# A change to a kernel

A Trainium2 kernel in Tile. Each change is traced through the code before it is run; then its result is given, and at the end why.

## The inputs

From the reference program:

~~~python
D_MODEL = 1024
BATCH = 1
SEQ = 1024
DEPTH = 1
CHUNK = 64
N_META = 16
N_HEADS = 8
HEAD_DIM = 64
V_HEAD_DIM = 2 * HEAD_DIM
ATT_QK = N_HEADS * 2 * HEAD_DIM
ATT_V = N_HEADS * V_HEAD_DIM
CONV_CH = D_MODEL
CONV_K = 31
D_FF = 2816
FFN_CONV_K = 3
QB = 128
NEG_INF = -1e30
IN_COLS = 2 * ATT_QK + ATT_V + 2 * CONV_CH + 2 * D_MODEL
kernel_name = "hybrid_diffattn_conformer_conv_stream_block"
_drawn_inputs = setup_inputs
def setup_inputs(seed: int = 0) -> dict:
    key = jax.random.key(seed)
    ks = jax.random.split(key, 24)
    f32 = jnp.float32
    nrm = lambda k, shape, scale: (jax.random.normal(k, shape, f32) * scale)
    gain = lambda k, shape: 1.0 + 0.05 * jax.random.normal(k, shape, f32)
    L = DEPTH
    return {
        "x": nrm(ks[0], (BATCH, SEQ, D_MODEL), 1.0),
        "meta_tokens": nrm(ks[1], (N_META, D_MODEL), 0.5),
        "norm_mix_w": gain(ks[2], (L, D_MODEL)),
        "w_in": nrm(ks[3], (L, D_MODEL, IN_COLS), D_MODEL ** -0.5),
        "lambda_q1": nrm(ks[4], (L, HEAD_DIM), 0.1),
        "lambda_k1": nrm(ks[5], (L, HEAD_DIM), 0.1),
        "lambda_q2": nrm(ks[6], (L, HEAD_DIM), 0.1),
        "lambda_k2": nrm(ks[7], (L, HEAD_DIM), 0.1),
        "subln_w": gain(ks[8], (L, V_HEAD_DIM)),
        "conv_dw_w": nrm(ks[9], (L, CONV_K, CONV_CH), CONV_K ** -0.5),
        "conv_dw_b": nrm(ks[10], (L, CONV_CH), 0.02),
        "conv_ln_w": gain(ks[11], (L, CONV_CH)),
        "conv_ln_b": nrm(ks[12], (L, CONV_CH), 0.02),
        "w_conv_out": nrm(ks[13], (L, CONV_CH, D_MODEL), CONV_CH ** -0.5),
        "w_out": nrm(ks[14], (L, D_MODEL, D_MODEL), D_MODEL ** -0.5),
        "norm_ffn_w": gain(ks[15], (L, D_MODEL)),
        "w_up": nrm(ks[16], (L, D_MODEL, 2 * D_FF), D_MODEL ** -0.5),
        "ffn_dw_w": nrm(ks[17], (L, FFN_CONV_K, 2 * D_FF), FFN_CONV_K ** -0.5),
        "ffn_dw_b": nrm(ks[18], (L, 2 * D_FF), 0.02),
        "w_down": nrm(ks[19], (L, D_FF, D_MODEL), D_FF ** -0.5),
        "norm_final_w": gain(ks[20], (D_MODEL,)),
    }
def setup_inputs(seed=0):
    import zlib
    import numpy as np
    out = dict(_drawn_inputs(seed))
    spreads = {}
    factors = {'lambda_k1': 4.194,
     'lambda_q2': 4.465,
     'conv_dw_b': 4.839,
     'conv_ln_w': 2.966,
     'conv_ln_b': 8.0,
     'ffn_dw_b': 4.263,
     'subln_w': 3.628,
     'norm_ffn_w': 2.941}
    for name, (base, spread) in spreads.items():
        noise = np.random.default_rng([zlib.crc32(name.encode()), seed]).standard_normal(out[name].shape)
        drawn = base * np.exp(spread * noise) if base else spread * noise
        out[name] = __import__('jax').numpy.asarray(drawn.astype(out[name].dtype))
    for name, factor in factors.items():
        out[name] = (out[name] * factor).astype(out[name].dtype)
    return out
~~~

## The kernel

This version passes the check below. Parts that the changes do not touch are left out, as marked.

~~~python
from contextlib import ExitStack
from functools import partial
import concourse.bass as bass
import concourse.tile as tile
from concourse import mybir
from concourse._compat import with_exitstack
from concourse.masks import make_identity
F32 = mybir.dt.float32
F32R = mybir.dt.float32r
AF = mybir.ActivationFunctionType
ALU = mybir.AluOpType
AX = mybir.AxisListType
PSUM = bass.MemoryType.PSUM
DRAM = bass.MemoryType.DRAM
P = 128
D = 1024
KT = 8
WARM = 18
T = 1040
NM = 16
T0 = 14
TN = T - T0
S = 1024
H = 8
HD = 64
CK = 31
FT = 22
LAMBDA_INIT = 0.2
CH_ALL = [(0, 348), (348, 346), (694, 346)]
# ... lines 30 to 45 stand in the diff
DIRECT = 2
W_LATER = 300
GROUPS = [3, 4, 4]
AHEAD, BEFORE = 5, 3
@with_exitstack
def trunk_kernel(
    ctx: ExitStack,
    tc: tile.TileContext,
    x: bass.AP,
    xT: bass.AP,
    w_in: bass.AP,
# ... lines 57 to 66 left out
):
    nc = tc.nc
    cpool = ctx.enter_context(tc.tile_pool(name="cpool", bufs=1, reuse_waits="tile"))
    wpool = ctx.enter_context(tc.tile_pool(name="wpool", bufs=1, reuse_waits="tile"))
    dpool = ctx.enter_context(tc.tile_pool(name="dpool", bufs=1, space=DRAM))
    def const(shape, name, dt=F32):
        return cpool.tile(shape, dt, tag=name, name=name)
    u_d = [dpool.tile([P, T], F32, tag=f"u_d{i}", name=f"u_d{i}") for i in range(H)]
    b12_d = [dpool.tile([P, KT // 2, T // 2], F32, tag=f"b12_d{i}", name=f"b12_d{i}") for i in range(2)]
    st_d = dpool.tile([P, TN], F32, tag="st_d", name="st_d")
    conv_d = [dpool.tile([P, TN], F32, tag=f"conv_d{i}", name=f"conv_d{i}") for i in range(H)]
    sga_d = [dpool.tile([P, TN], F32, tag=f"sga_d{i}", name=f"sga_d{i}") for i in range(H)]
    h_d = [dpool.tile([P, S], F32, tag=f"h_d{i}", name=f"h_d{i}") for i in range(KT)]
    a_d = [dpool.tile([P, S], F32, tag=f"a_d{i}", name=f"a_d{i}") for i in range(FT)]
    matt_d = [dpool.tile([P, S], F32, tag=f"matt_d{i}", name=f"matt_d{i}") for i in range(H)]
    sgc_d = [dpool.tile([P, TN], F32, tag=f"sgc_d{i}", name=f"sgc_d{i}") for i in range(H)]
# ... lines 83 to 85 left out
    nc.scalar.copy(ones_r, ones)
    ident = const([P, P], "ident")
    make_identity(nc, ident)
# ... lines 89 to 94 left out
    def load_w(src, later):
        raw = wpool.tile([P, KT * P], F32, tag="wraw", name="wraw", bufs=2)
        nc.sync.dma_start(raw, src)
        hi = wpool.tile([P, KT, P], F32R, tag="whi", name="whi", bufs=3)
        lo = wpool.tile([P, KT, P], F32R, tag="wlo", name="wlo", bufs=3)
        rv = raw.rearrange("p (k c) -> p k c", k=KT)
        tc.cur_priority += later
        nc.scalar.copy(hi, rv)
        nc.vector.tensor_tensor(out=lo, in0=rv, in1=hi.bitcast(F32), op=ALU.subtract)
        tc.cur_priority -= later
        return hi, lo
    class Weights:
        def __init__(self, srcs):
            self.srcs, self.ready, self.later = list(srcs), [], W_LATER
# ... lines 109 to 114 stand in the diff
            w = self.ready.pop(0)
            while self.srcs and len(self.ready) < 2:
                self.ahead()
            return w
    def mm3(ps, lh, ll, rh, rl, start, stop, on=False):
        nc.tensor.matmul(ps, lh, rh, start=start, stop=False, skip_group_check=on)
        nc.tensor.matmul(ps, lh, rl, start=False, stop=False, skip_group_check=on)
        nc.tensor.matmul(ps, ll, rh, start=False, stop=stop, skip_group_check=on)
    def proj(ps, w, xh, xl, o, n):
        for _ in projg(ps, w, xh, xl, o, n):
            pass
    def projg(ps, w, xh, xl, o, n):
        for k in range(KT):
            lo = xl[k] if isinstance(xl, list) else xl[:, k, :]
            mm3(ps, w[0][:, k, :], w[1][:, k, :], xh[:, k, o:o + n], lo[:, o:o + n],
                k == 0, k == KT - 1)
            if k % 2 and k < KT - 1:
                yield
    def rstd(dst, src, eps, n):
        nc.scalar.activation(dst, src, AF.Ln, bias=eps, scale=1.0 / n)
        nc.scalar.activation(dst, dst, AF.Exp, scale=-0.5)
    pa = ctx.enter_context(ExitStack())
    xnp = pa.enter_context(tc.tile_pool(name="xnp", bufs=1, side="right", reuse_waits="tile"))
    p1 = ctx.enter_context(ExitStack())
    ps_1 = p1.enter_context(tc.tile_pool(name="ps_1", bufs=4, space=PSUM))
    xh = xnp.tile([P, KT, T], F32R, tag="xh", name="xh")
    xl = xnp.tile([P, KT, T], F32R, tag="xl", name="xl")
    KH, HT, NH = KT // 2, T // 2, T // 4
    def quarter(f, t):
        return [x[:, KH * f:KH * f + KH, HT * t:HT * t + HT] for x in (xh, xl)]
# ... lines 145 to 147 left out
    def split(hi, lo, src):
        nc.scalar.copy(hi, src)
        nc.vector.tensor_tensor(out=lo, in0=src, in1=hi.bitcast(F32), op=ALU.subtract)
    def move(dst, src):
        nc.sync.dma_start(dst.bitcast(F32), src.bitcast(F32))
    warm = two("warm")
    for _ in range(WARM):
        nc.tensor.matmul(warm[:, 0, 0:P], ones, ones, start=True, stop=True)
    gate_tiles = [(40 + i, sga_d[i]) for i in range(H)] + [(48 + i, sgc_d[i]) for i in range(H)]
    weights = Weights([w_in[t] for t, _ in gate_tiles[:FIRST]])
# ... lines 158 to 161 left out
    taps = xnp.tile([P, KT, CK], F32, tag="taps", name="taps")
    tab = xnp.tile([P, KT, CK // 2 + 1], F32, tag="tab", name="tab")
    qm = xnp.tile([P, H, NM], F32, tag="qm", name="qm")
    km = xnp.tile([P, H, NM], F32, tag="km", name="km")
    vm = xnp.tile([P, H, NM], F32, tag="vm", name="vm")
    def gate(bank, w, dst, at):
        for c, (o, n) in enumerate(CH_OUT):
            ps = bank("ps_g")
            yield from projg(ps[:, :n], w, xh, xl, o, n)
            tg = tanhs[:, (at + c) % 2, :n]
            nc.scalar.activation(tg, ps[:, :n], AF.Tanh, scale=0.5)
            nc.sync.dma_start(dst[:, o - T0:o - T0 + n], tg)
# ... lines 174 to 180 stand in the diff
            for gi, (o, n) in enumerate(((0, 384), (384, 384), (768, 272))):
                tiles = []
                for t in range(o, o + n, P):
                    r = min(P, T - t)
                    xt = toks.tile([P, D], F32, tag="xt", name="xt", bufs=9)
                    nc.sync.dma_start(xt[:r], x[t:t + r, :])
                    tiles.append((t, r, xt))
                if gi == 0:
                    for _ in range(2):
                        weights.ahead()
                for t, r, xt in tiles:
                    c = rt[:r, t // P:t // P + 1]
                    nc.scalar.activation(toks.tile([P, D], F32, tag="sq", name="sq", bufs=3)[:r], xt[:r], AF.Square, accum_out=c)
                    nc.gpsimd.tensor_scalar(c, c, 1.0 / D, 1e-6, op0=ALU.mult, op1=ALU.add)
                    nc.gpsimd.tensor_tensor(out=c, in0=c, in1=half[:r], op=ALU.pow)
                    nc.vector.tensor_scalar(xt[:r], xt[:r], c, None, op0=ALU.mult)
                for k in range(KT):
                    if k % 2 == 0:
                        ps = two("ps_x")
                    xn = ps[:, k % 2, :]
                    for t, r, xt in tiles:
                        nc.tensor.transpose(xn[:, t - o:t - o + r], xt[:r, P * k:P * k + P], ident[:r, :r])
                    xn = xn[:, :n]
                    nw = pv[:, k:k + 1]
# ... lines 205 to 211 stand in the diff
        for part, d in zip(b12, b12_d):
            move(d, part)
        for i, (_, dst) in enumerate(gate_tiles[:FIRST]):
            for _ in gate(lambda name: two(name)[:, 0, :], weights(), dst, i):
# ... lines 216 to 222 stand in the diff
                    split(t[0][:, k], t[1][:, k], x_)
                else:
                    t4.append(x_)
        for k, x_ in enumerate(t4):
            split(b12[0][:, k], b12[1][:, k], x_)
        t4 = b12
    norm_ffn, norm_fin, ln_w, ln_b, dw_b = (pv[:, 8 * i:8 * i + 8] for i in range(1, 6))
    nc.sync.dma_start(taps, dww)
    nc.vector.tensor_scalar(taps, taps, 0.5, None, op0=ALU.mult)
    nc.vector.tensor_tensor(out=tab[:, :, 0:CK // 2], in0=taps[:, :, 0:CK - 1:2], in1=taps[:, :, 1:CK:2], op=ALU.add)
    nc.vector.tensor_copy(tab[:, :, CK // 2:], taps[:, :, CK - 1:CK])
# ... lines 234 to 237 left out
    lam_in = wx.tile([P, 4, P], F32, tag="s3", name="lam_in")[:, :, 0:HD]
    nc.sync.dma_start(lam_in, lam4)
    lam_p = lam_in[:, 0:2, :]
    nc.vector.tensor_tensor(out=lam_p, in0=lam_p, in1=lam_in[:, 2:4, :], op=ALU.mult)
# ... lines 242 to 244 left out
    neglam = const([P, 1], "neglam")
    nc.vector.tensor_tensor(out=neglam, in0=lam_s[:, 1:2], in1=lam_s[:, 0:1], op=ALU.subtract)
    nc.vector.tensor_scalar(neglam, neglam, -LAMBDA_INIT, None, op0=ALU.add)
    subs = const([P, 1], "subs")
    nc.vector.tensor_scalar(subs, pv[:, 48:49], 0.5 * (1.0 - LAMBDA_INIT), None, op0=ALU.mult)
    Z = CK - 1 - T0
    def conv(i, pool):
        n, m = TN // 2, TN // 2 + CK // 2
        tc.cur_priority += LATER
        u = pool.tile([P, Z + T], F32, tag="u", name="u")
        nc.gpsimd.memset(u[:, 0:Z], 0.0)
# ... lines 256 to 263 stand in the diff
        nc.vector.tensor_tensor(out=d1, in0=pair[:, 0:m, 0], in1=od[:, 0:m], op=ALU.subtract)
        nc.vector.tensor_tensor(out=d2, in0=pair[:, 1:m, 0], in1=od[:, 0:m - 1], op=ALU.subtract)
        tc.cur_priority -= LATER
        yield
        def tap(out, src, k, w, add):
            nc.vector.scalar_tensor_tensor(out=out, in0=src[:, k:k + n], scalar=w, in1=add,
                                           op0=ALU.mult, op1=ALU.add)
        work = [(t, od, k, tab[:, i, k:k + 1], t) for k in range(1, CK // 2 + 1)]
        for k in range(CK // 2 + 1):
            work.append((acc[:, 0, :], d1, k, taps[:, i, 2 * k:2 * k + 1], t if k == 0 else acc[:, 0, :]))
            if k < CK // 2:
                work.append((acc[:, 1, :], d2, k, taps[:, i, 2 * k + 1:2 * k + 2], t))
        while work:
            tc.cur_priority += LATER
            tap(*work.pop(0))
            tc.cur_priority -= LATER
            yield
# ... lines 281 to 286 left out
    def convs(which, pool):
        for i in which:
            yield from conv(i, pool)
    op1 = p1.enter_context(tc.tile_pool(name="op1", bufs=1, reuse_waits="tile"))
    slots = [0]
    def sparts(src):
        slots[0] += 1
        pool, tag, bufs = (wx, "x", 1) if slots[0] % 4 == 0 else (wpool, "", 3)
        hi = pool.tile([P, KT, P], F32R, tag=f"w{tag}hi", name="whi", bufs=bufs)
        lo = pool.tile([P, KT, P], F32R, tag=f"w{tag}lo", name="wlo", bufs=bufs)
        split(hi, lo, src)
        return [[hi[:, f:f + KH], lo[:, f:f + KH]] for f in (0, KH)]
    def sums(ta, tb):
        tc.cur_priority += W_LATER
        raws = []
        for t in (ta, tb):
            raw = wpool.tile([P, KT * P], F32, tag="wraw", name="wraw", bufs=2)
            nc.sync.dma_start(raw, w_in[t])
            raws.append(raw.rearrange("p (k c) -> p k c", k=KT))
        r1, r2 = raws
        (a11, a12), (a21, a22) = ([r[:, f:f + KH] for f in (0, KH)] for r in raws)
        f = {}
        f["a11"], f["a12"] = sparts(r1)
        tc.cur_priority -= W_LATER
        yield f
        tc.cur_priority += W_LATER
        s3 = wx.tile([P, KH, P], F32, tag="s3", name="s3")
        nc.vector.tensor_tensor(out=s3, in0=a11, in1=a21, op=ALU.subtract)
        nc.vector.tensor_tensor(out=a21, in0=a21, in1=a22, op=ALU.add)
        nc.vector.tensor_tensor(out=a11, in0=a21, in1=a11, op=ALU.subtract)
# ... lines 317 to 344 left out
        ps = two("ps_1")
# ... lines 346 to 348 left out
        f, ps, c11 = state
# ... lines 350 to 366 left out
        f, ps, other, c11, c12, c22 = state
# ... lines 368 to 385 left out
    done = [0]
    def side():
        done[0] += 1
        if done[0] > 8:
            for _ in range(3):
                next(early, None)
    order = [16, 8, 0]
    for i in range(1, H):
        order += [gate_tiles[FIRST + i - 1][0], 16 + i, 8 + i, i]
    order += [t for t, _ in gate_tiles[FIRST + H - 1:]]
    weights = Weights([w_in[t] for t in order] + [w_co[i] for i in range(KT)] + 2 * [w_o[i] for i in range(KT)])
    nxt = sums(*jobs[0][:2])
    first = next(nxt)
    for _ in nxt:
        pass
    state = begun(first)
    for n, job in enumerate(jobs):
        nxt = sums(*jobs[n + 1][:2]) if n + 1 < len(jobs) else iter(())
        f = next(nxt, None)
        state = grown(state, nxt, side)
        ahead = begun(f) if f else None
        job[2](*ended(state, nxt, side))
        state = ahead
    for _ in range(2):
        weights.ahead()
    for _ in early:
        pass
    p1.close()
    for part, d in zip(b12, b12_d):
        move(part, d)
    pm = ctx.enter_context(ExitStack())
    ps_m = pm.enter_context(tc.tile_pool(name="ps_m", bufs=2, space=PSUM))
    pt_a = ctx.enter_context(ExitStack())
    sp = pt_a.enter_context(tc.tile_pool(name="sp", bufs=1, reuse_waits="tile"))
    ps_s = pt_a.enter_context(tc.tile_pool(name="ps_s", bufs=2, space=PSUM))
    ps_t = pt_a.enter_context(tc.tile_pool(name="ps_t", bufs=1, space=PSUM))
    def bank(name, parts=P):
        return ps_m.tile([P, 512], F32, tag="bank", name=name)
    def tbank(name, tag="pt"):
        return ps_t.tile([P, 512], F32, tag=tag, name=name)
    R = [slice(0, HD), slice(HD, P)]
    def pair(name):
        return [sp.tile([P, T], F32R, tag=f"{name}{m}", name=f"{name}{m}", bufs=1) for m in range(2)]
    def key(kh, kl, w, o, n):
        ps = bank("ps_k")
        yield from projg(ps[:, :n], w, xh, xl, o, n)
        nc.scalar.copy(kh[0][:, o:o + n], ps[:, :n])
        nc.vector.tensor_tensor(out=kl[0][:, o:o + n], in0=ps[:, :n],
                                in1=kh[0][:, o:o + n].bitcast(F32), op=ALU.subtract)
        yield
    def key_twice(i, kh, kl):
        nc.gpsimd.tensor_tensor(out=km[:, i, :], in0=kh[0][:, 0:NM].bitcast(F32),
                                in1=kl[0][:, 0:NM].bitcast(F32), op=ALU.add)
        for k in (kh, kl):
# ... lines 440 to 483 stand in the diff
        nc.tensor.matmul(ps, qs, kh[m][:, k0:k0 + n], start=True, stop=False)
        nc.tensor.matmul(ps, qs, kl[m][:, k0:k0 + n], start=False, stop=True)
    M3 = [slice(32 * i, 32 * i + NM) for i in range(3)]
    def stack(dst, his, src):
        lo = ({0, 1, 2} - set(his)).pop()
        for i in his:
# ... lines 490 to 498 stand in the diff
                    t = 4 * b + c
                    nc.tensor.transpose(ps[:, c * P:(c + 1) * P], vt[:, NM + t * P:NM + (t + 1) * P], ident)
                src = ps.rearrange("p (c e) -> p c e", c=4)
                hi, lo = vh[:, 4 * b:4 * b + 4, :], vl[:, 4 * b:4 * b + 4, :]
            else:
                nc.tensor.transpose(ps[:NM, 0:P], vt[:, 0:NM], ident)
                stack(v3, (0, 1), ps[:NM, 0:P])
# ... lines 506 to 514 stand in the diff
            qk = (kh, kl, qq)
            mx = ap.tile([P, 4], F32, tag="mx", name="mx", bufs=3)
# ... lines 517 to 524 stand in the diff
                for m in range(2):
                    scores(ps[:, m, :max(L, 256)], m, q, 0, max(L, 256), *qk)
                nc.vector.memset(ps[0:HD, :, L - HD:L], NEG)
                nc.vector.tensor_reduce(out=mx[:, 0:2], in_=ps[:, :, :L], axis=AX.X, op=ALU.max, negate=True)
                for m in range(2):
                    nc.scalar.activation(p[m][:, :L], ps[:, m, :L], AF.Exp, bias=mx[:, m:m + 1],
                                         accum_out=sm[:, m:m + 1])
            else:
                for m in range(2):
                    n = L // 2 if L <= 1024 else 392
                    ps = ps_s.tile([P, 2, 512], F32, tag="s", name="ps_s")
                    for c in range(2):
                        scores(ps[:, c, :n], m, q, c * n, n, *qk)
                    if L <= 1024:
                        nc.vector.memset(ps[0:HD, 1, n - HD:n], NEG)
                        nc.vector.tensor_reduce(out=mx[:, m:m + 1], in_=ps[:, :, :n], axis=AX.XY,
                                                op=ALU.max, negate=True)
                    else:
                        r = L - 2 * n
                        p2 = tbank("ps_s2")
                        scores(p2[:, :r], m, q, 2 * n, r, *qk)
                        nc.vector.memset(p2[0:HD, r - HD:r], NEG)
# ... lines 547 to 553 left out
                    if L > 1024:
                        nc.scalar.activation(p[m][:, 2 * n:L], p2[:, :r], AF.Exp, bias=mx[:, m:m + 1],
                                             accum_out=sm[:, 2 + m:3 + m])
                if L > 1024:
# ... lines 558 to 560 left out
            nc.vector.tensor_tensor(out=rc[:, 1:2], in0=rc[:, 1:2], in1=neglam, op=ALU.mult)
            nc.scalar.activation(p[0][:, :L], p[0][:, :L], AF.Copy, scale=rc[:, 0:1])
            nc.vector.scalar_tensor_tensor(out=p[0][:, :L], in0=p[1][:, :L], scalar=rc[:, 1:2],
                                           in1=p[0][:, :L], op0=ALU.mult, op1=ALU.add)
            prob[j] = p[0]
        def turned(g, b):
            a = prob[2 * g], prob[2 * g + 1]
            pt = tbank("pt")
            if b < 0:
                for c in range(2):
                    nc.tensor.transpose(pt[:NM, c * P:(c + 1) * P], a[c][:, 0:NM], ident)
                stack(a3, (0, 2), pt[:NM, :2 * P])
                return
            else:
                for kk in range(2):
                    kt = 2 * b + kk
                    for c in range(2):
                        dst = pt[:, (2 * kk + c) * P:(2 * kk + c + 1) * P]
                        if kt <= 2 * g + c:
                            nc.tensor.transpose(dst, a[c][:, NM + kt * P:NM + (kt + 1) * P], ident)
                        else:
                            nc.scalar.activation(dst, ident, AF.Copy, scale=0.0)
                src = pt
                hi = ap.tile([P, 512], F32R, tag="ah", name="ah", bufs=2)
                lo = ap.tile([P, 512], F32R, tag="al", name="al", bufs=2)
            nc.scalar.copy(hi, src)
            nc.vector.tensor_tensor(out=lo, in0=src, in1=hi.bitcast(F32), op=ALU.subtract)
            part[g, b] = hi, lo
        def weighted(g, b):
            if b < 0:
                out[g] = tbank("po", "po")
# ... lines 592 to 619 stand in the diff
                nc.tensor.matmul(ps[:, c, :], ones_r, sqh[:, sl], start=True, stop=False)
                nc.tensor.matmul(ps[:, c, :], ones_r, sql[:, sl], start=False, stop=True)
# ... lines 622 to 647 stand in the diff
            if i % 2 == 0:
                two = ps_s.tile([P, 2, 512], F32, tag="s", name=name)
            ps = two[:, i % 2, :n]
            nc.tensor.matmul(ps, ones, st[:, o:o + n], start=True, stop=True)
# ... lines 652 to 658 stand in the diff
        nc.sync.dma_start(st, st_d)
        yield
        mean = sp.tile([P, 2, TN // 2], F32, tag="acc", name="mean", bufs=1).rearrange("p c n -> p (c n)")
        lnsums(st, "mean", lambda ps, o, n: nc.scalar.activation(mean[:, o:o + n], ps, AF.Copy, scale=1.0 / D))
        yield
        st = sp.tile([P, Z + T], F32, tag="u", name="st2", bufs=1)[:, :TN]
        for k in range(KT):
            c = row(k)
            nc.vector.tensor_tensor(out=c, in0=c, in1=mean, op=ALU.subtract)
            nc.sync.dma_start(conv_d[k], c)
            nc.scalar.activation(c if k else st, c, AF.Square)
            if k:
# ... lines 671 to 676 stand in the diff
        for m in range(2):
            for h in range(H):
                r = slice(HD * m, HD * m + HD)
                nc.tensor.matmul(ps[0:2, m, h * NM:(h + 1) * NM], qm[r, h, T0:NM], km[r, h, :], start=True, stop=True)
        s2 = ps[0:2, :, 0:H * NM].rearrange("p m (h k) -> p m h k", k=NM)
        m2 = const([2, 2, H, 1], "m2")
        e2 = ap.tile([2, 2, H, NM], F32, tag="p0s", name="e2", bufs=3)
        full = [2, 2, H, NM]
        nc.vector.tensor_reduce(out=m2, in_=s2, axis=AX.X, op=ALU.max)
        nc.vector.tensor_tensor(out=e2, in0=s2, in1=m2.to_broadcast(full), op=ALU.subtract)
        nc.scalar.activation(e2, e2, AF.Exp)
        nc.vector.tensor_reduce(out=m2, in_=e2, axis=AX.X, op=ALU.add)
        nc.vector.reciprocal(m2, m2)
        nc.vector.tensor_tensor(out=e2, in0=e2, in1=m2.to_broadcast(full), op=ALU.mult)
        a2 = const([2, H, NM], "a2")
        nc.vector.scalar_tensor_tensor(out=a2, in0=e2[:, 1], scalar=neglam[0:2], in1=e2[:, 0],
                                       op0=ALU.mult, op1=ALU.add)
        yield
        ps = tbank("ps_mt")
        for h in range(H):
            nc.tensor.transpose(ps[:NM, 2 * h:2 * h + 2], a2[:, h, :], ident[0:2, 0:2])
        a2t = const([NM, H, 2], "a2t")
        nc.vector.tensor_copy(a2t, ps[:NM, 0:2 * H].rearrange("p (h c) -> p h c", c=2))
        vmt = ap.tile([NM, H, P], F32, tag="p1", name="vmt", bufs=1)
        for b in range(2):
            yield
            ps = tbank("ps_mv")
            for c in range(4):
                nc.tensor.transpose(ps[:NM, c * P:(c + 1) * P], vm[:, 4 * b + c, :], ident)
            nc.vector.tensor_copy(vmt[:, 4 * b:4 * b + 4, :], ps[:NM].rearrange("p (h e) -> p h e", e=P))
        yield
        ps = tbank("ps_mo")
        for h in range(H):
            nc.tensor.matmul(ps[:, 2 * h:2 * h + 2], vmt[:, h, :], a2t[:, h, :], start=True, stop=True)
        oq = const([P, 2 * H], "oq")
        nc.scalar.activation(oq, ps[:, 0:2 * H], AF.Square)
        nc.scalar.activation(om, ps[:, 0:2 * H], AF.Copy, scale=subs)
        yield
        ps = tbank("ps_mr")
# ... lines 716 to 735 stand in the diff
    def wbank(name):
        turn[0] += 1
        if turn[0] % 4 == 0:
            return bank(name)
        return ps_b.tile([P, 512], F32, tag="bank", name=name)
    rp = ctx.enter_context(ExitStack())
    lp = rp.enter_context(tc.tile_pool(name="lp", bufs=1, reuse_waits="tile"))
    def row(name, dt=F32):
        return lp.tile([P, TN], dt, tag="row", name=name, bufs=12)
    ch = lp.tile([P, KT, TN], F32R, tag="ch", name="ch")
    cl = []
    def layernorm():
        for k in range(KT):
            c = row("c")
            nc.sync.dma_start(c, conv_d[k])
            nc.vector.tensor_tensor(out=c, in0=c, in1=rln, op=ALU.mult)
            y = row("y")
            nc.scalar.activation(y.rearrange("p (n two) -> p two n", two=2), c.rearrange("p (two n) -> p two n", two=2),
                                 AF.Silu, bias=ln_b[:, k:k + 1], scale=ln_w[:, k:k + 1])
            cl.append(row("cl", F32R))
            split(ch[:, k, :], cl[k], y)
            yield
    together(layernorm(), gates)
    for _ in gates:
        pass
    pa.close()
    pb = ctx.enter_context(ExitStack())
    bp = pb.enter_context(tc.tile_pool(name="bp", bufs=1, side="right", reuse_waits="tile"))
    mh = bp.tile([P, KT, 2 + TN], F32R, tag="mh", name="mmh")
    ml = bp.tile([P, KT, 2 + TN], F32R, tag="ml", name="mml")
    for m in (mh, ml):
        nc.scalar.activation(m[:, :, 0:2], ones[:, 0:2 * KT].rearrange("p (k c) -> p k c", c=2), AF.Copy, scale=0.0)
    mp = rp.enter_context(tc.tile_pool(name="mp", bufs=1, reuse_waits="tile"))
    for i in range(KT):
        if i == KT - 1:
            weights.later = 0
        w = weights()
        for o, n in CH:
            s = slice(o, o + n)
# ... lines 775 to 784 left out
            nc.vector.scalar_tensor_tensor(out=ma, in0=ga, scalar=1.0, in1=ma, op0=ALU.add, op1=ALU.mult)
# ... lines 786 to 798 left out
    op0 = ctx.enter_context(tc.tile_pool(name="op0", bufs=1, reuse_waits="tile"))
    x1 = ctx.enter_context(ExitStack())
    xp1 = x1.enter_context(tc.tile_pool(name="xp1", bufs=1, reuse_waits="tile"))
    hx = ctx.enter_context(ExitStack())
    op = hx.enter_context(tc.tile_pool(name="op", bufs=1, reuse_waits="tile"))
# ... lines 804 to 828 left out
        ps = banks("fss")
# ... lines 830 to 837 left out
    for _ in out_proj(0):
        pass
    b11, b21 = block(xp1, "b11"), block(xp1, "b21")
    for i, _ in enumerate(out_proj(1)):
# ... lines 842 to 844 left out
    fp = ctx.enter_context(tc.tile_pool(name="fp", bufs=1, side="right", reuse_waits="tile"))
    x2 = ctx.enter_context(ExitStack())
    xp2 = x2.enter_context(tc.tile_pool(name="xp2", bufs=1, side="right", reuse_waits="tile"))
# ... lines 848 to 875 left out
    while todo:
        grp, todo = todo[:3], todo[3:]
        ws = [halves(load_w(w_up[ct], 0)) for ct in grp]
# ... lines 879 to 891 left out
        (x11, x12), (x21, x22) = ([t[:, k] for t in b] for b in h1)
# ... lines 893 to 897 left out
    wp = ex.enter_context(tc.tile_pool(name="wp", bufs=1, reuse_waits="tile"))
    def parts(src, odd):
        n = src.shape[1]
        pool, tag, bufs = (wp, "x", 2) if odd else (wpool, "", 3)
        hi = pool.tile([P, KT, P], F32R, tag=f"w{tag}hi", name="whi", bufs=bufs)[:, :n]
# ... lines 903 to 905 left out
    def seven(p):
# ... lines 907 to 911 left out
            raw = pool.tile([P, KT * P], F32, tag=tag, name="wraw", bufs=2)
# ... lines 913 to 917 left out
        (s1, s2), (s3, s4) = ((s[:, 0:KH], s[:, KH:]) for s in (sa, sb))
        a11, a12, a21, a22 = a1[:, 0:KH], a1[:, KH:], a2[:, 0:KH], a2[:, KH:]
# ... lines 920 to 930 left out
        (a11, a12, a22), (s1, s2, s3, s4) = ws
# ... lines 932 to 940 left out
        ps = product(banks("ps_u"), (s1, t1))
# ... lines 942 to 952 left out
    ws = seven(DIRECT)
    for p in range(DIRECT, FT):
# ... lines 955 to 961 left out
        ws = nxt
# ... lines 963 to 965 left out
    rps = [ctx.enter_context(tc.tile_pool(name=f"rp{i}", bufs=1, reuse_waits="tile")) for i in range(2)]
    dp = ctx.enter_context(tc.tile_pool(name="dp", bufs=1, reuse_waits="tile"))
    lnp = ctx.enter_context(tc.tile_pool(name="lnp", bufs=1, side="right", reuse_waits="tile"))
# ... lines 969 to 997 left out
            hi, lo = (wpool.tile([P, S], F32R, tag=tag, name="part", bufs=3).rearrange("p (t n) -> p t n", t=2)
                      for tag in ("whi", "wlo"))
        else:
            hi, lo = (dp.tile([P, 2, 512], F32R, tag=tag, name="part", bufs=3) for tag in ("shi", "slo"))
# ... lines 1002 to 1014 left out
    ready = []
# ... lines 1016 to 1027 left out
    def add(i, units, s=slice(0, 512)):
        for u, ps in enumerate(units):
# ... lines 1030 to 1035 left out
    def summed(js):
        units = [banks("ps_d") for _ in range(2)]
        for j in js:
            prepare()
            wh, wl, xh, xl = ready.pop(0)
# ... lines 1041 to 1074 left out
        nc.scalar.activation(lnw, after, AF.Ln, bias=ones[:, 0:1], scale=0.0)
# ... lines 1076 to 1079 left out
    for _ in range(BEFORE):
# ... lines 1081 to 1085 left out
    for _ in range(AHEAD - BEFORE):
        prepare()
    for g, js in enumerate(pairs[:last]):
        for prod in ORDER:
            units = summed(js)
# ... lines 1091 to 1108 left out
    units = summed(js)
    for u, ps in enumerate(units):
# ... lines 1111 to 1116 left out
    units = summed(js)
    add(6, units)
    add(7, units)
    parts = []
    for _ in js:
# ... lines 1122 to 1127 left out
        ps = banks("ps_d").rearrange("p t (b n) -> p (t b) n", b=2)
# ... lines 1129 to 1138 left out
def kernel(x, meta_tokens, norm_mix_w, w_in, lambda_q1, lambda_k1, lambda_q2, lambda_k2,
# ... lines 1140 to 1171 left out
    arrays, args = {}, []
    for name, a in ins.items():
        arrays[f"in_{name}_dram"] = a
        args.append(nc.dram_tensor(f"in_{name}_dram", a.shape, mybir.dt.from_np(a.dtype), kind="ExternalInput").ap())
    args.append(nc.dram_tensor("out_dram", (P, KT, S), F32, kind="ExternalOutput").ap())
# ... lines 1177 to 1181 left out
~~~

## The check

Each version is built for the chip and then run in the instruction-level simulator with its race detector on. The run must end, and the outputs must be finite and agree with the reference within bounds. A version can fail by a data race, a semaphore race, a deadlock, NaN or inf, wrong values, a read of memory that it has not written, or a refusal by the build. The simulator fills memory that was never written with NaN and refuses most reads of bytes that still belong to an earlier tile. Tile gives a tile its slot at its first write; tiles of one tag take their slots in the order in which the code first writes them, while other ready work may be reordered; a deadlock over slots is found when the kernel is built.

## Change 1, to the kernel above

~~~diff
--- before.py
+++ after.py
@@ -30,16 +30,17 @@
 CH_OUT = [(14, 342), (356, 342), (698, 342)]
 NEG = -1e30
 UNITS = [
-    "s0 v0 n", "s1", "", "", "v1", "s2", "", "", "s3 v2 t0m", "", "t00", "", "a0m", "a00 s4", "t1m t10 s5",
-    "a1m", "t11", "a10", "t2m t20", "a11", "a2m s6", "t21 a20", "t22 a21", "s7", "", "a22", "", "", "", "",
-    "", "", "t3m", "t30", "", "", "t31 a3m", "", "a30", "", "t32 a31", "", "a32", "", "t33", "", "a33", "",
+    "", "", "", "", "", "s0", "s1", "v0", "", "s2", "v1", "", "v2 t0m", "s3", "t00", "a0m", "s4", "a00",
+    "t1m", "s5", "t10 a1m", "", "t11 a10", "s6", "a11", "s7", "t2m", "", "t20 a2m", "", "t21 a20", "",
+    "t22 a21", "", "a22", "", "t3m", "", "t30 a3m", "", "t31 a30", "", "t32 a31", "", "t33 a32", "", "a33",
+    "", "", "", "n",
 ]
 UNITS_8 = [
-    "v0 n s0 s1", "", "", "s2 v1", "", "v2", "t0m a0m", "", "s3 s4 t00 a00", "", "", "t1m s5 t10 s6", "",
-    "t11 a1m a10 t2m t21", "", "a11 t20", "", "a2m a20 a21", "t22 s7 a22", "t31", "t30 t3m", "", "a3m", "a30",
-    "a31", "t32", "a32", "t33 a33", "",
+    "s0 s1", "v0", "", "s2", "v1", "", "v2 t0m", "s3", "t00", "a0m", "s4 a00", "t1m", "s5", "t10 a1m", "", "t11 a10",
+    "s6", "a11", "s7", "t2m", "", "t20 a2m", "", "t21 a20", "", "t22 a21", "", "a22", "", "t3m", "", "t30 a3m", "",
+    "t31 a30", "", "t32 a31", "", "t33 a32", "", "a33", "", "n",
 ]
-STATS_FROM, METAS_FROM = 8, 18
+METAS_FROM = 8
 FIRST = 4
 EARLY = 2
 LATER = 1000
@@ -109,6 +110,10 @@
         def ahead(self):
             if self.srcs:
                 self.ready.append(load_w(self.srcs.pop(0), self.later))
+        def take(self):
+            if not self.ready:
+                self.ahead()
+            return self.ready.pop(0)
         def __call__(self):
             if not self.ready:
                 self.ahead()
@@ -174,7 +179,6 @@
             yield
     wx = p1.enter_context(tc.tile_pool(name="wx", bufs=1, reuse_waits="tile"))
     with tc.tile_pool(name="xp", bufs=1, reuse_waits="tile") as xp:
-        xf = xp.tile([P, KT, T], F32, tag="xf", name="xf")
         rt = xp.tile([P, 9], F32, tag="rt", name="rt")
         with tc.tile_pool(name="toks", bufs=1, side="right", reuse_waits="tile") as toks:
             nc.sync.dma_start(pv, pvec)
@@ -205,7 +209,6 @@
                     nc.scalar.activation(xh[:, k, o:o + n], xn, AF.Copy, scale=nw)
                     nc.vector.scalar_tensor_tensor(out=xl[:, k, o:o + n], in0=xn, scalar=nw,
                                                    in1=xh[:, k, o:o + n].bitcast(F32), op0=ALU.mult, op1=ALU.subtract)
-                    nc.scalar.activation(xf[:, k, o:o + n], xn, AF.Copy, scale=nw)
         tp = p1.enter_context(tc.tile_pool(name="tp", bufs=1, side="right", reuse_waits="tile"))
         t1, t2, t3 = ([tp.tile([P, KH, HT], F32R, tag=f"t{i}{part}", name=f"t{i}{part}") for part in "hl"]
                       for i in range(1, 4))
@@ -216,7 +219,11 @@
                 pass
         t4 = []
         for k in range(KH):
-            (x11, x12), (x21, x22) = ([xf[:, k + f, HT * t:HT * t + HT] for t in range(2)] for f in (0, KH))
+            xf = [xp.tile([P, T], F32, tag=f"xf{f}", name="xf", bufs=4 if f else 2) for f in range(2)]
+            for f, x_ in enumerate(xf):
+                nc.vector.tensor_tensor(out=x_, in0=xh[:, k + KH * f].bitcast(F32), in1=xl[:, k + KH * f].bitcast(F32),
+                                        op=ALU.add)
+            (x11, x12), (x21, x22) = ([x_[:, HT * t:HT * t + HT] for t in range(2)] for x_ in xf)
             for x_, a, b, t in ((x11, x12, x11, t1), (x12, x22, x12, t3), (x22, x22, x11, t2), (x21, x21, x22, None)):
                 nc.vector.tensor_tensor(out=x_, in0=a, in1=b, op=ALU.subtract)
                 if t:
@@ -256,8 +263,8 @@
         nc.sync.dma_start(u[:, Z:], u_d[i])
         pair = u.rearrange("p (n two) -> p n two", two=2)
         od = pair[:, :, 1]
-        d1 = pool.tile([P, m], F32, tag="d1", name="d1", bufs=1)
-        d2 = pool.tile([P, m - 1], F32, tag="d2", name="d2", bufs=1)
+        d = pool.tile([P, 2 * m], F32, tag="d", name="d", bufs=1)
+        d1, d2 = d[:, 0:m], d[:, m:2 * m - 1]
         acc = pool.tile([P, 2, n], F32, tag="acc", name="acc", bufs=1)
         t = acc[:, 1, :]
         nc.scalar.activation(t, od[:, 0:n], AF.Identity, bias=dw_b[:, i:i + 1], scale=tab[:, i, 0:1])
@@ -440,44 +447,59 @@
             for r in R[::-1]:
                 move(k[1][r, :], k[0][R[1], :])
             move(k[0][R[1], :], k[0][R[0], :])
-    def query(i, q, w):
+    def query(i, q, w, o, n):
         sc = HD ** -0.5
-        for o, n in CH_OUT:
-            ps = bank("ps_q")
-            yield from projg(ps[:, :n], w, xh, xl, o, n)
-            if o == T0:
-                nc.scalar.activation(qm[:, i, T0:NM], ps[:, 0:2], AF.Copy, scale=sc)
-            nc.scalar.activation(q[0][:, o:o + n], ps[:, :n], AF.Copy, scale=sc)
-            nc.vector.scalar_tensor_tensor(
-                out=q[1][:, o:o + n], in0=ps[:, :n], scalar=sc, in1=q[0][:, o:o + n].bitcast(F32),
-                op0=ALU.mult, op1=ALU.subtract)
-            yield
-        s = slice(T0, T)
-        t = sp.tile([P, T], F32R, tag="qt", name="qt", bufs=1)[0:HD]
-        move(t[:, s], q[0][R[1], s])
-        move(q[0][R[1], s], q[1][R[0], s])
-        move(q[1][R[0], s], t[:, s])
-    def value(i, vt, w):
-        for o, n in CH_ALL:
-            ps = bank("ps_v")
-            yield from projg(ps[:, :n], w, xh, xl, o, n)
-            nc.scalar.copy(vt[:, o:o + n], ps[:, :n])
-            yield
-        nc.gpsimd.tensor_copy(vm[:, i, :], vt[:, 0:NM])
+        ps = bank("ps_q")
+        yield from projg(ps[:, :n], w, xh, xl, o, n)
+        s = slice(o, o + n)
+        if o == T0:
+            nc.scalar.activation(qm[:, i, T0:NM], ps[:, 0:2], AF.Copy, scale=sc)
+        nc.scalar.activation(q[0][:, s], ps[:, :n], AF.Copy, scale=sc)
+        nc.scalar.activation(q[1][R[1], s], ps[R[1], :n], AF.Copy, scale=sc)
+        low = sp.tile([P, 342], F32R, tag="qt", name="qt", bufs=2)[:, :n]
+        nc.vector.scalar_tensor_tensor(
+            out=low, in0=ps[:, :n], scalar=sc, in1=q[0][:, s].bitcast(F32),
+            op0=ALU.mult, op1=ALU.subtract)
+        move(q[0][R[1], s], low[R[0]])
+        move(q[1][R[0], s], low[R[1]])
+        yield
+    def value(vt, w, o, n):
+        ps = bank("ps_v")
+        yield from projg(ps[:, :n], w, xh, xl, o, n)
+        nc.scalar.copy(vt[:, o:o + n], ps[:, :n])
+        yield
     heads = {}
     def inputs(i):
+        parts = [lambda: (partial(value, sp.tile([P, T], F32, tag="vt", name="vt", bufs=1)), CH_ALL),
+                 lambda: (partial(key, pair("kh"), pair("kl")), CH_ALL),
+                 lambda: (partial(query, i, pair("q")), CH_OUT)]
+        done = []
+        def end(n):
+            f = done[n][0].args
+            if n == 0:
+                nc.gpsimd.tensor_copy(vm[:, i, :], f[0][:, 0:NM])
+            if n == 1:
+                key_twice(i, *f)
         if i:
             n = FIRST + i - 1
             yield from gate(bank, weights(), gate_tiles[n][1], n)
-        vt = sp.tile([P, T], F32, tag="vt", name="vt", bufs=1)
-        yield from value(i, vt, weights())
-        wk = weights()
-        kh, kl = pair("kh"), pair("kl")
-        for o, n in CH_ALL:
-            yield from key(kh, kl, wk, o, n)
-        key_twice(i, kh, kl)
-        q = pair("q")
-        yield from query(i, q, weights())
+            for n, part in enumerate(parts):
+                done.append(part())
+                w = weights()
+                for c in done[n][1]:
+                    yield from done[n][0](w, *c)
+                end(n)
+        else:
+            done = [part() for part in parts]
+            ws = [weights.take() for _ in parts]
+            for c in range(3):
+                for n, w in enumerate(ws):
+                    yield from done[n][0](w, *done[n][1][c])
+                    if c == 2:
+                        end(n)
+            for _ in range(2):
+                weights.ahead()
+        vt, (kh, kl), q = done[0][0].args[0], done[1][0].args, done[2][0].args[1]
         heads[i] = vt, kh, kl, q
     def scores(ps, m, q0, k0, n, kh, kl, q):
         qs = q[m][:, q0:q0 + P]
@@ -490,9 +512,13 @@
             nc.scalar.copy(dst[M3[i], :], src)
         nc.vector.tensor_tensor(out=dst[M3[lo], :], in0=src, in1=dst[M3[0], :].bitcast(F32), op=ALU.subtract)
     def attention(h, vt, kh, kl, qq, units=UNITS):
-        vh = sp.tile([P, H, P], F32R, tag="vh", name="vh", bufs=1)
-        vl = sp.tile([P, H, P], F32R, tag="vl", name="vl", bufs=1)
+        late = {}
+        def mine(tag, shape, dt):
+            if tag not in late:
+                late[tag] = sp.tile(shape, dt, tag=tag, name=tag, bufs=1)
+            return late[tag]
         def tokens(b):
+            vh, vl = (mine(t, [P, H, P], F32R) for t in ("vh", "vl"))
             ps = tbank("ps_vt")
             if b < 2:
                 for c in range(4):
@@ -506,9 +532,6 @@
                 return
             nc.scalar.copy(hi, src)
             nc.vector.tensor_tensor(out=lo, in0=src, in1=hi.bitcast(F32), op=ALU.subtract)
-        os = sp.tile([P, S], F32, tag="os", name="os", bufs=1)
-        sqh = sp.tile([P, S], F32R, tag="sqh", name="sqh", bufs=1)
-        sql = sp.tile([P, S], F32R, tag="sql", name="sql", bufs=1)
         prob, meta, part, out = {}, {}, {}, {}
         def probs(j):
             q, L = NM + P * j, NM + P * (j + 1)
@@ -517,8 +540,10 @@
             sm = ap.tile([P, 4], F32, tag="sm", name="sm", bufs=3)
             if L <= 528:
                 p = [ap.tile([P, 528], F32, tag="p0s", name="p0s", bufs=3)]
+            elif L <= 784:
+                p = [ap.tile([P, 784], F32, tag="p0m", name="p0m", bufs=2)]
             else:
-                p = [ap.tile([P, T], F32, tag="p0l", name="p0l", bufs=3)]
+                p = [ap.tile([P, T], F32, tag="p0l", name="p0l", bufs=2)]
             p.append(ap.tile([P, T], F32, tag="p1", name="p1", bufs=1))
             if L <= 512:
                 ps = ps_s.tile([P, 2, 512], F32, tag="s", name="ps_s")
@@ -592,28 +617,22 @@
                 nc.tensor.matmul(out[g][:, :2 * P], v3, a3, start=True, stop=False)
                 return
             hi, lo = part[g, b]
+            vh, vl = late["vh"], late["vl"]
             for kk in range(2):
                 kt = 2 * b + kk
                 sl = slice(2 * P * kk, 2 * P * kk + 2 * P)
                 mm3(out[g][:, :2 * P], vh[:, kt, :], vl[:, kt, :], hi[:, sl], lo[:, sl],
                     False, kt == 2 * g + 1)
             if b == g:
+                os, sqh, sql = mine("os", [P, S], F32), mine("sqh", [P, S], F32R), mine("sql", [P, S], F32R)
                 sl = slice(2 * P * g, 2 * P * g + 2 * P)
                 o, sq = out[g][:, :2 * P], out[g][:, 2 * P:]
                 nc.scalar.activation(sqh[:, sl], o, AF.Square)
                 nc.scalar.activation(sq, o, AF.Square)
                 nc.scalar.activation(os[:, sl], o, AF.Copy, scale=subs)
                 nc.vector.tensor_tensor(out=sql[:, sl], in0=sq, in1=sqh[:, sl].bitcast(F32), op=ALU.subtract)
-        for unit in units:
-            for what in unit.split():
-                n = [-1 if x == "m" else int(x) for x in what[1:]]
-                {"v": tokens, "s": probs, "t": turned, "a": weighted, "n": norm}[what[0]](*n)
-            yield
-        ending.append((h, os, sqh, sql))
-    ending = []
-    def norm():
-        if ending:
-            h, os, sqh, sql = ending.pop()
+        def norm():
+            os, sqh, sql = (late[t] for t in ("os", "sqh", "sql"))
             ps = ps_s.tile([P, 2, 512], F32, tag="s", name="ps_ss")
             for c in range(2):
                 sl = slice(512 * c, 512 * c + 512)
@@ -622,26 +641,19 @@
             rstd(ps, ps, eps6, P)
             nc.vector.tensor_tensor(out=os, in0=os, in1=ps.rearrange("p c n -> p (c n)"), op=ALU.mult)
             nc.sync.dma_start(matt_d[h], os)
+        for unit in units:
+            for what in unit.split():
+                n = [-1 if x == "m" else int(x) for x in what[1:]]
+                {"v": tokens, "s": probs, "t": turned, "a": weighted, "n": norm}[what[0]](*n)
+            yield
     def together(main, *sides):
         for _ in main:
             for side in sides:
                 next(side, None)
-    late = convs(range(EARLY, H), sp)
-    together(inputs(0), late)
-    ap = pt_a.enter_context(tc.tile_pool(name="ap", bufs=1, reuse_waits="tile"))
-    v3 = ap.tile([64 + NM, P], F32R, tag="v3", name="v3", bufs=1)
-    a3 = ap.tile([64 + NM, 2 * P], F32R, tag="a3", name="a3", bufs=1)
-    for t in (v3, a3):
-        nc.scalar.activation(t[:, 0:P], ident[0:64 + NM, :], AF.Copy, scale=0.0)
-    nc.scalar.activation(a3[:, P:], ident[0:64 + NM, :], AF.Copy, scale=0.0)
-    for i in range(1, H):
-        scores_of = attention(i - 1, *heads[i - 1])
-        together(inputs(i), scores_of, late)
-        for _ in scores_of:
-            pass
-    for _ in late:
-        pass
-    gates = (x for n, (_, d) in enumerate(gate_tiles[FIRST + H - 1:]) for x in gate(bank, weights(), d, n))
+    CH = [(o - T0, n) for o, n in CH_OUT]
+    def aside():
+        yield from convs(range(EARLY, H), sp)
+        yield from lnstats()
     rln = xnp.tile([P, TN], F32, tag="rln", name="rln")
     def lnsums(st, name, func):
         for i, (o, n) in enumerate(CH):
@@ -652,7 +664,7 @@
             func(ps, o, n)
     def lnstats():
         def row(k):
-            c = sp.tile([P, T], F32, tag=("qt", "vt")[k % 2], name="lnc", bufs=1)[:, :TN]
+            c = sp.tile([P, TN + CK - 1], F32, tag="d", name="lnc", bufs=1)[:, :TN]
             nc.sync.dma_start(c, conv_d[k])
             return c
         st = sp.tile([P, Z + T], F32, tag="u", name="st", bufs=1)[:, :TN]
@@ -671,6 +683,22 @@
                 nc.vector.tensor_tensor(out=st, in0=st, in1=c, op=ALU.add)
             yield
         lnsums(st, "var", lambda ps, o, n: rstd(rln[:, o:o + n], ps, eps5, D))
+    late = aside()
+    together(inputs(0), late)
+    ap = pt_a.enter_context(tc.tile_pool(name="ap", bufs=1, reuse_waits="tile"))
+    v3 = ap.tile([64 + NM, P], F32R, tag="v3", name="v3", bufs=1)
+    a3 = ap.tile([64 + NM, 2 * P], F32R, tag="a3", name="a3", bufs=1)
+    for t in (v3, a3):
+        nc.scalar.activation(t[:, 0:P], ident[0:64 + NM, :], AF.Copy, scale=0.0)
+    nc.scalar.activation(a3[:, P:], ident[0:64 + NM, :], AF.Copy, scale=0.0)
+    before = iter(())
+    for i in range(1, H):
+        this = attention(i - 1, *heads[i - 1])
+        together(inputs(i), before, this, late)
+        before = this
+    for _ in late:
+        pass
+    gates = (x for n, (_, d) in enumerate(gate_tiles[FIRST + H - 1:]) for x in gate(bank, weights(), d, n))
     om = const([P, 2 * H], "om")
     def metas():
         ps = ps_s.tile([P, 2, 512], F32, tag="s", name="ps_ms")
@@ -716,20 +744,15 @@
         nc.tensor.matmul(ps[:, 0:2 * H], ones, oq, start=True, stop=True)
         rstd(oq, ps[:, 0:2 * H], eps6, P)
         nc.vector.tensor_tensor(out=om, in0=om, in1=oq, op=ALU.mult)
-    CH = [(o - T0, n) for o, n in CH_OUT]
-    stats, meta = lnstats(), metas()
+    meta = metas()
     for j, _ in enumerate(attention(H - 1, *heads[H - 1], UNITS_8)):
         for _ in range(1 + j % 2):
             next(gates, None)
-        if j >= STATS_FROM:
-            next(stats, None)
-        if j >= METAS_FROM:
+        next(before, None)
+        if j >= METAS_FROM and j % 3 == 0:
             next(meta, None)
-    for side in (stats, meta):
-        for _ in side:
-            next(gates, None)
-    norm()
-    next(gates, None)
+    for _ in meta:
+        next(gates, None)
     pt_a.close()
     ps_b = pm.enter_context(tc.tile_pool(name="ps_b", bufs=6, space=PSUM))
     turn = [0]
~~~

### Trace

1. The diff, hunk by hunk.
 - `UNITS`, `UNITS_8`: new order, "n" last. `STATS_FROM` goes, `METAS_FROM` is 8.
 - `Weights.take`: pops with no refill.
 - `xf`: whole tile removed; per-k tiles of tags xf0 (2) and xf1 (4), rebuilt as xh + xl.
 - `conv`: d1 and d2 become slices of one tile, tag d.
 - `query`, `value`, `inputs`: per-chunk; head 0 interleaves three weights; tag qt is now 342 wide with 2 slots.
 - `attention`: vh, vl, os, sqh, sql made late; p0l split into p0m (2) and p0l (2); `norm` becomes local.
 - `lnstats` moves into `late` after the convs, row tag d.
 - Driver: `before` carries the previous attention; `metas` steps at j >= 8 with j % 3 == 0.

2. xf rebuild. Does t4 lose data? Each k appends x21, a slice of an xf1 tile; k = 0..3 gives four live tiles in four slots. x11 and x12 live in xf0 and are read only in their own trip, so two slots serve. xh and xl are read for k and k+4 before the final `split(b12...)`, which follows the whole loop. VectorE gets two SBUF inputs starting at partition 0. Closed; space falls from 33280 to 24960 bytes.

3. Weights. Two `ahead()` calls precede head 0; `take` pops 16 and 8, then loads 0: three pairs in the three whi/wlo slots. They match value, key, query. The two later `ahead()` calls follow the last projections in the code, so they wait only on earlier work. Closed.

4. Partials. `partial(value, vt)` called with (w, o, n) fits; `.args` of key is (kh, kl), and `.args[1]` of query is q. `end(1)` calls `key_twice(i, kh, kl)` after its third chunk. Closed.

5. Query halves. q[0] ends as hi of component 0 in R[0] and its low part in R[1]. q[1] ends as the low part of component 1 in R[0] and hi in R[1]. `key_twice` puts the same k[0][R[1]] in both halves of k[1], so the half order of q[1] does not change the sum. `low` is computed before `move(q[0][R[1], s], low[R[0]])` overwrites its input, and Tile orders that. Closed.

6. conv. n = 513, m = 528, Z + T = 1056. d1 is 528 wide, d2 is d[:, 528:1055] = 527. The last tap on d2 is k = 14, 14 + 513 = 527; on d1 k = 15, 528. The lnstats row is also 1056 wide. It keeps one row at a time: load, subtract mean, store, square, add. One slot serves. `lnstats` starts after the last conv in the same generator, and CH, rln, lnsums are defined before `late` first steps. Closed.

7. Steady heads. `inputs(i)` yields 12 for each of gate, value, key, query: 48. `UNITS` has 18 + 14 + 15 + 4 = 51, so 48 run and "", "", "n" run as `before` in the next trip.
 - vt(i) is first written at step 16, v2 is unit 13.
 - kh(i) is first written at step 28, s7 is unit 26.
 - q(i) is first written at step 40.
 - The next v0 is unit 8, after a33 at 47 of the head before.
 - "n" at step 3 precedes the next os write at unit 18.
 s3 is unit 14 and needs the p0s slot of prob 0, released by t00 at 15; t00 needs prob 0, prob 1, pt, ah and al, nothing from s3, so no cycle arises there.

8. Last head with metas. `UNITS_8` indices: 12 "s5", 13 "t10 a1m", 14 "", 15 "t11 a10", 16 "s6", 17 "a11", 18 "s7", 19 "t2m", 21 "t20 a2m". The meta step comes after unit j, at j = 9, 12, 15, 18, 21.
 - j = 9: scores, e2, a2.
 - j = 12: ps_mt, a2t, then `vmt = ap.tile(... tag="p1", ... bufs=1)`, not yet written.
 - j = 15: ps_mv for b = 0, first write of vmt[:, 0:4].
 - j = 18: ps_mv for b = 1, write of vmt[:, 4:8].
 - j = 21: `ps_mo` matmuls read all of vmt.
 The e2 slot in p0s comes after s3 and t00, so it is free. vmt is different: its life spans units 16 and 18, which also take tag p1.

9. Can s6 and s7 simply wait for vmt? First-write order on p1 is s5, vmt, s6, s7, with one slot. s6's p[1] waits until vmt is released, that is until the ps_mo matmuls at j = 21. s7's p[1] waits on s6's.

 s7 has L = 1040 > 1024, so each m takes `p2 = tbank("ps_s2")`, tag pt, and `ps_t` has bufs=1. For m = 0 the exponential writes p[0] in p0l, which has 2 slots, so it proceeds. For m = 1, `nc.scalar.activation(p[m][:, 2 * n:L], p2[:, :r], ...)` reads p2 and writes p[1]. It cannot run without the p1 slot, so that p2 keeps the sole pt bank.

10. Does vmt's completion need pt after that p2? At j = 18 the attention unit runs first, then the meta step issues `ps = tbank("ps_mv")` for b = 1. In pt's first-write order this ps_mv follows s7's second p2. The cycle is:
 - ps_mv (b = 1) waits for p2 (m = 1) to be released;
 - p2 waits for the exponential into s7's p[1];
 - that waits for s6's p[1], which waits for vmt's release;
 - vmt's release waits for ps_mo, which reads vmt[:, 4:8], written from ps_mv (b = 1).
 Could reordering escape? First writes within a tag keep code order, and both p1 and pt have one slot, so no ready work breaks it. ps_mo itself is also a pt tile behind it. The left-out lines 547 to 553 do not matter: the deciding write and read of p2 are printed.

 In the earlier version `METAS_FROM` was 18 and unit 18 "t22 s7 a22" held the last score unit, so every p1 of the attention preceded vmt. The new number places vmt between s5 and s6.

11. Space, briefly: p0m plus p0l is 3648 elements against 3120, or 2112 bytes more; qt is 684 against 1040, or 1424 bytes less; d is about level. The net growth is under 1 KiB, and the total cannot be formed from the printed lines. lnsums and norm fill and consume their ps_s tile without a yield between.

12. Weighing: the value and layout changes close, and space is only a small uncertainty. The p1/pt cycle in the last head is certain on every schedule, and the slot allocator meets it at build time. The forecast is a deadlock over slots.

Verdict before the run: it deadlocks (chance of passing: 4 in 100).

### Result

The version deadlocked.

~~~text
DeadlockException: Deadlock detected!
Tile p1_9378 (needed by I-9394, InstActivation from kernel.py::577) is waiting for a slot of tag 'p1' (without tag= or offset=, a tile's tag is its name) of pool 'ap' (bufs=1); all of that tag's slots are held by vmt_9307.
Tile ps_mv_9481 (needed by I-9482, InstMatmult from kernel.py::733) is waiting for a slot of tag 'pt' of pool 'ps_t' (bufs=1); all of that tag's slots are held by ps_s2_9458.
Tile ps_ss_9861 (needed by I-9862, InstMatmult from kernel.py::639) is waiting for a slot of tag 's' of pool 'ps_s' (bufs=2); all of that tag's slots are held by ps_s_9387, ps_s_9453.
Tile whi_10073 (needed by I-10075, InstTensorCopy from kernel.py::103) is waiting for a slot of tag 'whi' (without tag= or offset=, a tile's tag is its name) of pool 'wpool' (bufs=3); all of that tag's slots are held by whi_9587, whi_9721, whi_9958.
Tile wraw_10301 (needed by I-10302, InstDMACopy from kernel.py::98) is waiting for a slot of tag 'wraw' (without tag= or offset=, a tile's tag is its name) of pool 'wpool' (bufs=2); all of that tag's slots are held by wraw_10071, wraw_10186.
If the tiles on a line above must be live at the same time, raise bufs= for their tag or give some of them another tag.
  line 1200, in kernel: with tile.TileContext(nc) as tc:
~~~

## Trying a fix

Step 10 found this cycle: p1_9378 is the p[1] of s6 behind vmt_9307, and ps_mv_9481 is the b = 1 bank behind ps_s2_9458 of s7. `METAS_FROM = 8` sets it off; vmt's first write must follow s7, unit 18.

~~~diff
--- before.py
+++ after.py
@@ -41,5 +41,5 @@
     "t31 a30", "", "t32 a31", "", "t33 a32", "", "a33", "", "n",
 ]
-METAS_FROM = 8
+METAS_FROM = 12
 FIRST = 4
 EARLY = 2
~~~

The meta steps now come after units 12, 15, 18, 21, 24 and 27. The third first writes vmt after s7 has taken p1, so the order is s5, s6, s7, vmt, and s7 needs no later pt bank. The e2 tile still follows s3 in p0s, whose older slots t00 frees. No space is added. The remaining risk is a race or a wrong value that the deadlock hid; a pass is likely. Chance of passing: 80 in 100.

The patched version passed the check.

The pass confirms that the slots no longer deadlock, that the check finds no second fault behind it, that the space holds, and that values hold in the simulator; the patched version was not run on a chip. The patch cures the fault by order alone: `vmt` now waits for the release of s7's `p[1]`, and no score unit waits for `vmt`. The "must" above is stricter than the rule: had `vmt`'s last reader, the `ps_mo` matmuls, come before s7's `pt` banks, this cycle would be absent too. It gives up a little of the earlier start of `metas`: the first step follows unit 12, not 9. No hunk was tested alone.

## Why change 1 failed

The rule is the check's own: tiles of one tag are first written in code order, and a slot passes on only when its holder is released. In a one-slot tag, a tile whose last producer needs something that work queued behind it holds until that work gets the slot can never be released. Before the change, a start at 18, after the attention's last score unit, kept all of vmt's life behind the attention's uses of `p1`; the patch restores that order with a start at 12.

On a chip. The build stops while the instructions are being ordered, so no program exists and nothing reaches a chip.

The trace in hindsight. The forecast of the deadlock was right. Steps 8 to 10 decided it: the order of the meta steps, the one-slot `p1`, and the `pt` bank kept by the second `p2`. The message shows the two slot waits, on `vmt` and on `ps_s2`; the links that join them into a cycle are read from the code. Step 11 could not total the space from the printed lines. The patched version differs only in the value of `METAS_FROM`, so its pass settles for the check the doubts on the xf rebuild, the query halves, the shared d tile, the head-0 weights and the space.

To carry over. When a change moves a side generator's steps among the main units, list the first writes of every tag they share whose slots can all be held at once, in the new order. Then check that no producer or reader of the side tile needs a slot whose holder's release waits, directly or through other tiles, on a tile queued behind the side tile.
